# A change to a kernel

A Trainium2 kernel in raw Bass. Each change is traced through the code before it is run; then its result is given, and at the end why.

## The inputs

From the reference program:

~~~python
D_MODEL = 1024
BATCH = 1
SEQ = 512
DEPTH = 2
DEC_BATCH = 8
DEC_SEQ = 8
PAST_LEN = 1024
PAGE_SIZE = 128
N_A = DEPTH // 2
N_B = DEPTH - N_A
DN_HEADS = 6
DN_DK = 128
DN_DV = 128
DN_CONV = 4
DN_CHUNK = 64
DN_QKV = DN_HEADS * (2 * DN_DK + DN_DV)
DN_WIDTH = DN_HEADS * DN_DV
SB_HEADS = 12
SB_DH = 64
SB_WIDTH = SB_HEADS * SB_DH
SB_BIAS_INIT = -9.0
Q_BLOCK = 128
N_MEM = 256
MEM_HEADS = 4
MEM_DH = 64
MEM_WIDTH = MEM_HEADS * MEM_DH
D_FF = 2816
FFN_CONV = 3
EPS = 1e-6
A_DN_COLS = DN_QKV + DN_WIDTH + 2 * DN_HEADS
A_IN_COLS = A_DN_COLS + MEM_WIDTH
A_MIX = DN_WIDTH + MEM_WIDTH
B_IN_COLS = SB_WIDTH + MEM_WIDTH
B_MIX = SB_WIDTH + MEM_WIDTH
kernel_name = "yoco_deltanet_stickbreaking_decoder_step"
~~~

The reference program's inputs, by name, type and shape:

~~~text
x_prompt: float32 [1, 512, 1024]
x_sample: float32 [8, 8, 1024]
mem_prompt: float32 [1, 256, 1024]
cache_k: float32 [80, 128, 12, 64]
cache_v: float32 [80, 128, 12, 64]
page_table: int32 [8, 8]
cache_mem_k: float32 [2, 8, 256, 4, 64]
cache_mem_v: float32 [2, 8, 256, 4, 64]
state_dn: float32 [1, 8, 6, 128, 128]
state_dn_conv: float32 [1, 8, 3, 2304]
state_ffn_conv: float32 [2, 8, 2, 5632]
norm_mix_pre: float32 [2, 1024]
norm_mix_post: float32 [2, 1024]
norm_ffn_pre: float32 [2, 1024]
norm_ffn_post: float32 [2, 1024]
w_in_a: float32 [1, 1024, 3340]
w_out_a: float32 [1, 1024, 1024]
dn_conv_w: float32 [1, 4, 2304]
dn_a_log: float32 [1, 6]
dn_dt_bias: float32 [1, 6]
dn_o_gain: float32 [1, 128]
kv_norm: float32 [1024]
w_kv: float32 [1024, 1536]
w_in_b: float32 [1, 1024, 1024]
w_out_b: float32 [1, 1024, 1024]
sb_bias: float32 [1, 12]
mem_norm: float32 [2, 1024]
w_mem_kv: float32 [2, 1024, 512]
ffn_w_up: float32 [2, 1024, 5632]
ffn_conv_w: float32 [2, 3, 5632]
ffn_conv_b: float32 [2, 5632]
ffn_w_down: float32 [2, 2816, 1024]
~~~

## The kernel

This version passes the check below. Parts that the changes do not touch are left out, as marked.

~~~python
from contextlib import ExitStack
import numpy as np
import concourse.bass as bass
from concourse import mybir
from concourse.alu_op_type import AluOpType as ALU
ACT = mybir.ActivationFunctionType
F32 = mybir.dt.float32
F32R = mybir.dt.float32r
I32 = mybir.dt.int32
AX_X = mybir.AxisListType.X
P = 128
D_MODEL = 1024
KD = D_MODEL // P
SEQ = 512
DEC_B, DEC_T = 8, 8
NS = DEC_B * DEC_T
NT = SEQ + NS
HALF = NT // 2
DN_H = 6
# ... lines 20 to 23 left out
SBC = SB_H * DH // P
MEMC = 2
N_MEM = 256
# ... lines 27 to 32 left out
NEG = -1.0e30
EPS = 1e-6
EXP_LN = "natural_log_exp_and_others"
SILU, GELU = "silu_and_others", "gelu_apprx_tanh_and_others"
NCH = SEQ // P
KVR = SBC * NT + NCH * SBC * P + SBC * P
ARENA = (QKV + DN_H + 2 * KD) * NT + KVR
# ... lines 40 to 45 stand in the diff
    def mark(self, name):
        assert self.names[self.next % self.n] == name, (name, self.names[self.next % self.n])
        self.next += 1
        return 1
    def at(self, name, turn=0):
        return (turn + 1) * self.n + self.names.index(name) + 1
    def skip(self, eng, turn, *names):
        for name in names:
            self.mark(name)
        before = self.at(names[0], turn) - 1
        if before:
            eng.wait_ge(self.sem, before)
        eng.sem_inc(self.sem, len(names))
# ... lines 59 to 62 left out
def constants():
    s, t = np.arange(P)[:, None], np.arange(P)[None, :]
    same8 = s // 8 == t // 8
    f = lambda m: m.astype(np.float32)
    neg = lambda m: np.where(m, 0.0, NEG).astype(np.float32)
# ... lines 68 to 74 stand in the diff
    pick = f(np.array([[[2 * block_of(k, r // 32)[1] + r % 16 // 8 == h for h in range(SB_H)] for k in range(2)]
                       for r in range(P)])).reshape(P, -1)
    sb = np.concatenate([f(s >= t), neg(s < t), np.zeros((P, SEQ - P), np.float32), new, pick], 1)
    return common, dn, sb
# ... lines 79 to 101 left out
def build(nc, d):
    with ExitStack() as ctx:
        def sb(name, *shape, dt=F32):
            return ctx.enter_context(nc.sbuf_tensor(name, list(shape), dt))
        def sem(name):
            return ctx.enter_context(nc.semaphore(name))
        PB = ctx.enter_context(nc.psum_tensor("PB", [P, 8, 512], F32))
        hT = sb("hT", P, KD, NT)
        at = nc.sbuf_base
        arena = sb("arena", P, ARENA)
        BIG, MIX, XN = (QKV + DN_H), (QKV + DN_H) + KD, (QKV + DN_H) + 2 * KD
        big = arena[:, 0:BIG * NT]
        allv = arena[:, 0:CH * NT].rearrange("p (c n) -> p c n", n=NT)
        mixT, xnT = allv[:, BIG:MIX, :], allv[:, MIX:XN, :]
        ring = sb("ring", P, 2, SLOT)
        kvr = arena[:, XN * NT:ARENA]
        mb_at = nc.sbuf_base
        membuf = sb("membuf", P, 4 * SLOT)
        wparts = nc.alloc_sbuf_tensor_at("wparts", [P, 2, 2, SLOT], F32R, offset=mb_at)
        mkv = sb("mkv", P, 2, 2, 2, N_MEM)
        mq = sb("mq", P, MEMC, NT)
# ... lines 123 to 129 stand in the diff
        cstate = sb("cstate", P, 2 * FF * DEC_B * 2)
        cnew = sb("cnew", P, 2 * FF * (DEC_B + 1) * 2)
        stats = sb("stats", P, 5 * NT)
        rstd, rstd_in, sqsum, sqone, sqtwo = (stats[:, i * NT:(i + 1) * NT] for i in range(5))
        vstage = (sqsum, sqone)
        wba = sb("wba", P, KD, 2 * DN_H)
        tok = sb("tok", P, 9, NCH + 1, DN_H)
        small = sb("small", P, 52)
        memx = sb("memx", P, N_MEM)
        sbias = sb("sbias", P, 2)
# ... lines 140 to 147 stand in the diff
        pick = pconst[:, P + SEQ + SETS * NS:P + SEQ + SETS * NS + 2 * SB_H].rearrange("p (k h) -> p k h", k=2)
        CSB = P + SEQ + SETS * NS + 2 * SB_H
        sq = allv[:, BIG - 2:BIG, :]
        A, R = slice(0, KD), slice(MIX, XN)
        M, U, Z = slice(BIG, MIX), slice(KD, 2 * KD), slice(2 * KD, BIG)
        PLACE = {"in_a": (Z, R, M), "out_a": (M, R, M), "k": (U, R, M), "in_b": (A, Z, A), "out_b": (M, R, M)}
        for layer in range(2):
            PLACE[f"up{layer}"] = (M, R, M)
            PLACE[f"down{layer}"] = (slice(0, FF), slice(FF, 2 * FF), slice(0, FF))
# ... lines 157 to 162 left out
        PLACE = {n: (allv[:, x, :], parts[h.start, h.stop], parts[lo.start, lo.stop]) for n, (x, h, lo) in PLACE.items()}
# ... lines 164 to 206 left out
        def store(eng, out, src):
            eng.dma_start(out, src).then_inc(stored, 16)
            n_stored[0] += 16
        class Own:
            def __init__(self, s):
                self.sem, self.value = s, 0
            def inc(self):
                self.value += 1
                return 1
        dv, ac, po = Own(dve_own), Own(act_own), Own(pool_own)
# ... lines 217 to 234 left out
        (qn, kn, eg, ktk, vb, wk, gamT, LT, Tm, TT, M1, BT, WTn, qdec, Sst) = (tile6(i) for i in range(15))
        sqq, sqk, rq, rk = Tm, TT, M1, BT
        bigv = big[:, :].rearrange("p (c n) -> p c n", n=NT)
        ug, ib = vb, wk
# ... lines 239 to 244 stand in the diff
                 for a in (LT, WTn, kn)]
# ... lines 246 to 259 stand in the diff
                if l < n - 1:
                    pe += f"x{l}_1 "
                pe += f"xt{l}_1 "
            pe += "wt0 wt1 "
            if sample:
                pe += "sv0 sv1 nt0 nt1 o0 o1 sa0 sb0 sa1 sb1 os0 os1 "
# ... lines 266 to 288 stand in the diff
        dn_p = steps("dn", dn_table(LEVELS, False))
        dn_s = steps("dns", dn_table(LEVELS_S, True))
        s8_in, s8_out = sem("s8_in"), sem("s8_out")
        mem_slot = [membuf[:, x * SLOT:(x + 1) * SLOT] for x in range(4)]
        MEM_SLOTS = [0, 1, 0, 1, 2, 3, 0, 1]
        MEM_TURN = [1, 1, 2, 2, 1, 1, 3, 3]
        rcm = small[:, 48:50]
# ... lines 296 to 316 left out
        def act_exp(act, dst, n, last):
            last.then_inc(ac.sem, ac.inc())
            act.wait_ge(ac.sem, ac.value)
            nc.scalar.activation(dst[:, 0:n], dst[:, 0:n], ACT.Exp, scale=-0.5).then_inc(rstd_ready, 1)
# ... lines 321 to 328 left out
        def mem_unit(pe, n, bank_):
            layer, value, w = n // 4, (n % 2, n % 4 // 2)[n // 4], mem_slot[MEM_SLOTS[n]]
# ... lines 331 to 339 left out
        def dve_mem_key(dve, dst, bank_):
            nc.vector.tensor_tensor(dst, PB[:, bank_, 0:N_MEM], rstd[:, 0:N_MEM], ALU.mult).then_inc(mem_out, 1)
# ... lines 342 to 369 left out
        def act_scaled(act, name, k, m, dst, part=None):
# ... lines 371 to 401 left out
        def x_lo_half(dve, name, b, c):
            _, h, lo = PLACE[name]
# ... lines 404 to 407 left out
        def act_x_of(act, name, c):
            _, h, _ = PLACE[name]
# ... lines 410 to 425 left out
        def act_pre(act, name, after, b, c):
            _, h, _ = PLACE[name]
# ... lines 428 to 520 left out
        def act_xhi(act, name, ready, chunks=None):
            x, h, _ = PLACE[name]
# ... lines 523 to 527 left out
        def x_lo(eng, ops, name, chunks=None):
# ... lines 529 to 532 left out
        def products(pe, name, dst, k, c, block, start, stop):
            _, h, lo = PLACE[name]
# ... lines 535 to 542 left out
        def products_half(pe, name, dst, k, c, block, b, start, stop):
            _, h, lo = PLACE[name]
# ... lines 545 to 677 left out
        def dve_normed(dve, name, u, dst, scale=None):
# ... lines 679 to 908 left out
        def dve_tokens(dve):
# ... lines 910 to 947 left out
            dve.wait_ge(dv.sem, dv.value)
# ... lines 949 to 951 left out
        def dve_sums(dve):
# ... lines 953 to 958 left out
            last.then_inc(dv.sem, dv.inc())
            dve.wait_ge(dv.sem, dv.value)
# ... lines 961 to 973 left out
        def dn_pe(pe, s, c, before, levels, T, sample):
# ... lines 975 to 978 left out
            bs, bt = before
            pe.wait_ge(bs["dve"].sem, bs["dve"].at("s5", bt))
            wait("pool", "ug")
# ... lines 982 to 984 left out
            for g in G:
                wait("act", f"sq{g}")
                if g:
                    pe.wait_ge(mem_out, NCH + 1 if sample else bt + 2)
# ... lines 989 to 991 left out
            wait("pool", "ib")
# ... lines 993 to 995 left out
            def kk(g):
# ... lines 997 to 1000 left out
                last.then_inc(S_, mark(f"kk{g}"))
            def kq(g):
# ... lines 1003 to 1006 left out
                last.then_inc(S_, mark(f"kq{g}"))
            def kt(g):
                wait("act", f"eg{g}")
                for h in range(3):
                    last = nc.tensor.transpose(bank(6 + g, T, P)[:, h, :], kn[:, 3 * g + h, 0:T], ident)
# ... lines 1012 to 1049 stand in the diff
                        last = nc.tensor.matmul(bank(4 + g, T, T)[:, h - 3 * g, :], M1[0:T, h, 0:T], TT[0:T, h, 0:T],
# ... lines 1051 to 1057 stand in the diff
                                            start=True, stop=True)
                last.then_inc(S_, mark(f"wt{g}"))
            if not sample:
                for g in G:
                    wait("act", f"wt{g}")
                    for h in range(3 * g, 3 * g + 3):
                        dst = bank(2 + g)[:, h - 3 * g, :]
                        nc.tensor.matmul(dst, TT[:, h, :], vb[:, h, :], start=True, stop=False)
                        last = nc.tensor.matmul(dst, WTn[:, h, :], Sst[:, h, :], start=False, stop=True)
                    last.then_inc(S_, mark(f"vn{g}"))
                wait("pool", "qd")
                for g in G:
                    wait("act", f"vn{g}")
                    for h in range(3 * g, 3 * g + 3):
                        dst = bank(4 + g)[:, h - 3 * g, :]
# ... lines 1073 to 1075 left out
                for g in G:
                    wait("dve", f"wk{g}")
# ... lines 1078 to 1081 left out
                for g in G:
                    wait("act", f"os{g}")
                    nc.tensor.matmul(bank(g), ones, heads(osq, g), start=True, stop=True).then_inc(S_, mark(f"os{g}"))
                return
            mem_of = lambda n, bank_: (pe.wait_ge(mem_scaled, n + 1), mem_unit(pe, n, bank_))
            wait("dve", "vb1")
            mem_of(4, 6)
            wait("pool", "qd")
            pe.wait_ge(s8_in, 16 * DN_H)
            for g in G:
                wait("act", f"wt{g}")
                for h in range(3 * g, 3 * g + 3):
                    dst = bank(4 + g)[:, h - 3 * g, :]
# ... lines 1095 to 1129 left out
        def dn_act(act, s, c, before, levels, T, sample, cols):
# ... lines 1131 to 1133 left out
            bs, bt = before
            act.wait_ge(bs["pe"].sem, bs["pe"].at("os1", bt))
            act.wait_ge(bs["dve"].sem, bs["dve"].at("on1", bt))
# ... lines 1137 to 1146 left out
                nc.scalar.activation(f, f, ACT.Exp, scale=-0.5).then_inc(S_, mark(f"r{g}"))
            for g in G:
                wait("dve", f"ga{g}2")
# ... lines 1150 to 1162 stand in the diff
                    nc.scalar.activation(heads(WTn, g, P, T), bank(g, P, T), ACT.Copy, scale=-1.0).then_inc(S_, mark(f"wt{g}"))
                for g in G:
                    wait("pe", f"vn{g}")
                    nc.scalar.activation(heads(vnew, g, T, P), bank(2 + g, T, P), ACT.Copy).then_inc(S_, mark(f"vn{g}"))
            else:
                for g in G:
                    wait("pe", f"wt{g}")
                    nc.scalar.activation(qdec[:, 3 * g:3 * g + 3, T:], bank(g, P, T), ACT.Copy,
                                         scale=-1.0).then_inc(S_, mark(f"wt{g}"))
                for g in G:
                    wait("pe", f"sv{g}")
                    nc.scalar.activation(heads(Tm, g), bank(4 + g), ACT.Copy).then_inc(S_, mark(f"nt{g}"))
# ... lines 1175 to 1177 left out
                for g in G:
                    wait("pe", f"nt{g}")
                    nc.scalar.activation(heads(vnew, g, T, P), bank(2 + g, T, P), ACT.Copy).then_inc(S_, mark(f"vn{g}"))
            for g in G:
                wait("pe", f"o{g}")
                nc.scalar.activation(heads(osq, g, P, T), bank(4 + g, P, T), ACT.Square).then_inc(S_, mark(f"os{g}"))
# ... lines 1184 to 1187 left out
            for g in G:
                wait("act", f"ol{g}")
                nc.scalar.activation(heads(ro, g, P, T), heads(ro, g, P, T), ACT.Exp, scale=-0.5).then_inc(S_, mark(f"or{g}"))
        def dn_dve(dve, s, c, before, levels, T, sample, cols, out):
# ... lines 1192 to 1194 left out
            bs, bt = before
            dve.wait_ge(bs["pe"].sem, bs["pe"].at("os1", bt))
# ... lines 1197 to 1199 left out
            def qn_(g):
                wait("act", f"r{g}")
                dve.wait_ge(bs["dve"].sem, bs["dve"].at("oz1", bt))
                nc.vector.scalar_tensor_tensor(out=heads(qn, g, P, T), in0=cols(0, g), scalar=float(P) ** -0.5,
                                               in1=heads(rq, g, P, T), op0=ALU.mult, op1=ALU.mult).then_inc(S_, mark(f"qn{g}"))
            def kn_(g):
                wait("act", f"r{g}")
                nc.vector.tensor_tensor(heads(kn, g, P, T), cols(1, g), heads(rk, g, P, T), ALU.mult).then_inc(S_, mark(f"kn{g}"))
            def lt(g):
# ... lines 1209 to 1222 stand in the diff
            def at(g):
                wait("pe", f"kq{g}")
                nc.vector.tensor_tensor(heads(gamT, g, T, T), bank(2 * g + 1, T, T), heads(gamT, g, T, T), ALU.mult).then_inc(S_, mark(f"at{g}"))
            def kd(g):
                wait("pe", f"kt{g}")
                nc.vector.tensor_tensor(heads(ktk, g, T, P), bank(6 + g, T, P), bc(5, g), ALU.mult).then_inc(S_, mark(f"kd{g}"))
                nc.vector.tensor_tensor(heads(wk, g, T, P), bank(6 + g, T, P), bc(6, g), ALU.mult).then_inc(S_, mark(f"wk{g}"))
            for g in G:
                wait("pe", f"gb{g}")
                for h in range(3):
# ... lines 1233 to 1255 stand in the diff
                    wait("pe", f"s{g}")
                    nc.vector.scalar_tensor_tensor(out=Sst[:, h, :], in0=Sst[:, h, :], scalar=eg[:, h, T - 1:T],
                                                   in1=bank(6 + g)[:, h % 3, :], op0=ALU.mult, op1=ALU.add).then_inc(S_, mark(f"s{h}"))
            def on(g):
                wait("act", f"or{g}")
                nc.vector.scalar_tensor_tensor(out=heads(qn, g, P, T), in0=bank(4 + g, P, T), scalar=ogain,
                                               in1=heads(ro, g, P, T), op0=ALU.mult, op1=ALU.mult).then_inc(S_, mark(f"on{g}"))
            def oz(g):
                wait("dve", f"on{g}")
                nc.vector.tensor_tensor(out(g), heads(qn, g, P, T), cols(3, g), ALU.mult).then_inc(S_, mark(f"oz{g}"))
            def vm(h):
                wait("act", f"vn{h // 3}")
                if h >= 3:
                    wait("pe", f"sb{h - 3}")
                nc.vector.tensor_tensor(vmask[h % 3], vnew[0:T, h, :].unsqueeze(1).to_broadcast([T, 4, P]),
                                        mask4.unsqueeze(2).to_broadcast([T, 4, P]), ALU.mult).then_inc(S_, mark(f"vm{h}"))
            def sn(h):
                wait("pe", f"sb{h}")
                wait("pool", f"sd{h}")
                b0 = (6, 0)[h % 2]
                nc.vector.tensor_tensor(S8[h], S8[h], PB[:, b0:b0 + 2, :].rearrange("p a (b n) -> p (a b) n", n=P),
                                        ALU.add).then_inc(S_, mark(f"sn{h}"))
# ... lines 1278 to 1289 left out
        def dn_pool(pool, s, c, before, levels, T, sample, vcols):
# ... lines 1291 to 1293 left out
            bs, bt = before
# ... lines 1295 to 1298 left out
            pool.wait_ge(bs["pe"].sem, bs["pe"].at("vn1", bt))
            cum = (cum8 if sample else cumT)[0:T, 0:T]
            def six(m, i):
                return (m.unsqueeze(1).to_broadcast([T, DN_H, T]), tile_of(i, T, ct, 0, DN_H).unsqueeze(2).to_broadcast([T, DN_H, T]))
            a, b = six(cum, 1)
            nc.gpsimd.tensor_tensor(ug[0:T, :, 0:T], a, b, ALU.mult).then_inc(S_, mark("ug"))
# ... lines 1305 to 1318 stand in the diff
            wait("act", "eg1")
            wait("dve", "qn1")
            nc.gpsimd.tensor_tensor(qdec[:, :, 0:T], qn[:, :, 0:T], eg[:, :, 0:T], ALU.mult).then_inc(S_, mark("qd"))
            if not sample:
# ... lines 1323 to 1325 left out
            for h in range(DN_H):
                wait("pe", f"sv{h // 3}")
                nc.gpsimd.tensor_tensor(S8[h], S8[h], eg[:, h, DEC_T - 1:T:DEC_T].unsqueeze(2).to_broadcast([P, DEC_B, P]),
                                        ALU.mult).then_inc(S_, mark(f"sd{h}"))
        def dn_cols(c):
            def f(part, g):
                r = bigv[:, DN_H * part + 3 * g:DN_H * part + 3 * g + 3, :]
                return r[:, :, SEQ:NT] if isinstance(c, int) else r[:, :, bass.ds(c * P, P)]
            return f
        def dn_pairs(c):
            def f(g):
                r = bigv[:, 0:2 * DN_H, SEQ:NT] if isinstance(c, int) else bigv[:, 0:2 * DN_H, bass.ds(c * P, P)]
                return r.rearrange("p (a h) n -> p a h n", a=2)[:, :, 3 * g:3 * g + 3, :]
            return f
        def dn_run(eng, e, fn, extra, after=lambda i, value: None):
            eng.sem_inc(dn_p[e].sem, dn_p[e].n)
            eng.sem_inc(dn_s[e].sem, dn_s[e].n)
            with eng.Fori(0, NCH // 2) as i:
                for value in range(2):
                    c = 2 * i + value
                    fn(eng, dn_p, c, (dn_p, 2 * i + (value - 1)), LEVELS, P, False, *extra(c))
                    after(i, value)
            fn(eng, dn_s, NCH, (dn_p, NCH - 1), LEVELS_S, NS, True, *extra(NCH))
        def pe_mem_kv(pe, i, value):
            pe.wait_ge(mem_scaled, 2 * i + (value + 1))
            mem_unit(pe, value, 3)
        def dve_mem_kv(dve, i, value):
            dve.wait_ge(mem_done, 2 * i + (value + 1))
            if value == 0:
                dve_mem_key(dve, mkv[:, 0, 0, bass.ds(i, 1), :].rearrange("p a n -> p (a n)"), 3)
            else:
                for t in range(2):
                    last = nc.vector.tensor_scalar(mkv[:, 0, 1, t, bass.ds(i * P, P)], PB[:, 3, t * P:(t + 1) * P],
                                                   rcm[:, t:t + 1], None, ALU.mult)
                last.then_inc(mem_out, 1)
        def pool_mem_kv(pool, i, value):
            pool.wait_ge(mem_w[value], 16 * i + 16)
            pool_mem_w(pool, value, mem_slot[value], 0)
        xs_ = xflat
        prob = [xs_[:, i * 1024:(i + 1) * 1024].rearrange("p (h m) -> p h m", h=4) for i in range(2)]
        probT = [xs_[:, i * 1024:(i + 1) * 1024].rearrange("p (x t) -> p x t", x=8) for i in range(2, 4)]
        vmax, vsum, vrec = ([small[:, o_:o_ + 4], small[:, o_ + 13:o_ + 17]] for o_ in (20, 24, 28))
# ... lines 1368 to 1447 left out
        def act_mem(act, layer):
            def exped(t):
# ... lines 1450 to 1452 left out
                for h in range(4 if t < NCH else 2):
                    src = (PB[:, 2 * (t % 2) + h // 2, (h % 2) * N_MEM:(h % 2 + 1) * N_MEM] if t < NCH
# ... lines 1455 to 1485 left out
            for e in range(2):
                for f in range(MEMC):
                    h = 2 * f + e
                    src = PB[64 * e:64 * e + 64, 6, :].rearrange("p (g f b x) -> p g f b x", g=2, f=MEMC, b=4)
# ... lines 1490 to 1737 left out
                                 ACT.Copy).then_inc(S.sem, S.mark("t0"))
            act.wait_ge(st["pe"].sem, st["pe"].at("t2", k))
            nc.scalar.activation(wT[0:NS, PAGES, :], PB[0:NS, 6, P:2 * P], ACT.Copy).then_inc(S.sem, S.mark("t2"))
        def act_set_m(act, k):
# ... lines 1742 to 1744 left out
            for e in range(2):
                half = slice(64 * e, 64 * e + 64)
                for bb in range(2):
                    x = 16 * bb + 8 * e
                    src = PB[half, 6, (2 + bb) * P:(3 + bb) * P]
                    if k % 3 == 1:
                        dst = mixT[half, f0:f0 + 2, SEQ:NT].rearrange("p f (r b t) -> p r b f t", b=2, t=DEC_T)[
                            :, pair:pair + 2, bb, :, :]
                        src = src.rearrange("p (r f x) -> p r f x", r=2, x=32)[:, :, :, x:x + DEC_T]
                    else:
                        dst = mixT[half, 0:4, SEQ + (2 * pair + bb) * DEC_T:SEQ + (2 * pair + bb + 1) * DEC_T]
                        src = src.rearrange("p (f x) -> p f x", x=32)[:, :, x:x + DEC_T]
# ... lines 1757 to 1940 left out
        def pool_queries(pool):
# ... lines 1942 to 1944 left out
            for e in range(2):
                half = slice(64 * e, 64 * e + 64)
                for bb in range(2):
                    src = mixT[half, 0:SBC, SEQ:NT].rearrange("p f (r b t) -> p r b f t", b=2, t=DEC_T)
# ... lines 1949 to 1992 left out
        def _(pe):
# ... lines 1994 to 2023 left out
        def _(act):
# ... lines 2025 to 2073 left out
        def _(dve):
# ... lines 2075 to 2087 left out
            for u in range(QKV, QKV + DN_H):
                dve_normed(dve, "in_a", u, bigv[:, u, :])
            dve_tokens(dve)
            dve_normed(dve, "in_a", QKV + DN_H, mq[:, 0, :], DH ** -0.5)
            dve_sums(dve)
            dve_normed(dve, "in_a", QKV + DN_H + 1, mq[:, 1, :], DH ** -0.5)
            dve.wait_ge(tk_pe, 3)
            nc.vector.tensor_copy(rcm, PB[:, 6, 0:2 * P:P]).then_inc(tk_dve, 1)
            dve.wait_ge(z_gated, DN_H)
            dve.wait_ge(gated, 2 + QKV)
            dn_run(dve, "dve", dn_dve, lambda c: (dn_cols(c), (lambda g: mixT[:, 3 * g:3 * g + 3, SEQ:NT]) if isinstance(c, int)
                                                 else (lambda g: mixT[:, 3 * g:3 * g + 3, bass.ds(c * P, P)])),
                   lambda i, value: dve_mem_kv(dve, i, value))
            dve_mem(dve, 0)
            dve_lo(dve, "out_a", 0, 0)
            x_lo(dve, nc.vector, "out_a")
            dve_lo(dve, "out_a", 0, 1)
            dve_out(dve, "out_a", "mix_post0", "up0")
            for layer in range(2):
# ... lines 2107 to 2120 left out
        def _(pool):
# ... lines 2122 to 2137 left out
            nc.gpsimd.memset(Sst[:, :, :], 0.0).then_inc(po.sem, po.inc())
            for x in range(2):
                pool.wait_ge(po.sem, po.value)
                nc.gpsimd.tensor_copy(mask4[32 * x:32 * x + 32, :],
                                      same8[32 * x:32 * x + 32, 32 * x:32 * x + 32:DEC_T]).then_inc(po.sem, po.inc())
            pool.wait_ge(po.sem, po.value)
            pool.wait_ge(tk_dve, 5)
            pool.wait_ge(unit_done, UNIT0["out_a"])
            dn_run(pool, "pool", dn_pool, lambda c: ((bigv[:, 2 * DN_H:3 * DN_H, SEQ:NT] if isinstance(c, int)
                                                      else bigv[:, 2 * DN_H:3 * DN_H, bass.ds(c * P, P)]),),
                   lambda i, value: pool_mem_kv(pool, i, value))
            pool.wait_ge(dn_s["dve"].sem, dn_s["dve"].at("oz1"))
            pool_mem(pool, 0)
            for layer in range(2):
                if layer:
                    pool.dma_start(pconst[:, 0:CSB], d["c_sb"]).then_inc(consts_b, 16)
                    pool.wait_ge(evacuated, UNIT0["in_b"] + UNITS["in_b"])
# ... lines 2155 to 2172 left out
        def _(sp):
            def load(s, dst, src):
                sp.dma_start(dst, src).then_inc(s, 16)
# ... lines 2176 to 2200 left out
            def feed(name, first=0, count=None):
                n = UNITS[name] if count is None else count
                def pair(i, first):
                    u0, s0 = UNIT0[name] + first, SPLIT0[name] + first
                    for k in range(2):
                        sp.wait_ge(lo_ready, 2 * i + (s0 + k - 1))
                        r = 2 * i + (u0 + k)
                        src = d["w8"][r] if isinstance(r, int) else d["w8"][bass.ds(r, 1), :, :].rearrange("a p n -> p (a n)")
                        sp.dma_start(ring[:, k, :], src).then_inc(w_full[k], 16)
# ... lines 2210 to 2288 left out
def kernel(**inputs):
# ... lines 2290 to 2360 left out
    mkv = r["o_mkv"].reshape(P, 2, 2, 2, N_MEM)
# ... lines 2362 to 2368 left out
~~~

## The check

Each version is built for the chip and then run in the instruction-level simulator with its race detector on. The run must end, and the outputs must be finite and agree with the reference within bounds. A version can fail by a data race, a semaphore race, a deadlock, NaN or inf, wrong values, a read of memory that it has not written, or a refusal by the build. The simulator fills memory that was never written with NaN and refuses most reads of bytes that still belong to an earlier tile.

## Change 1, to the kernel above

~~~diff
--- before.py
+++ after.py
@@ -40,6 +40,7 @@
 CH = ARENA // NT
 LEVELS = 7
 LEVELS_S = 3
+DN_CONST = 8 * P + 6 * 32
 class Steps:
     def __init__(self, sem, names):
         self.sem, self.names, self.n, self.next = sem, names, len(names), 0
@@ -68,7 +69,9 @@
     levels = [f((s >> (l + 1) == t >> (l + 1)) & (((t >> l) & 1) == 1) & (((s >> l) & 1) == 0))
               for l in range(LEVELS)]
     common = np.concatenate([np.ones((P, P), np.float32), f(s == t)], 1)
-    dn = np.concatenate(levels + [f(s <= t), neg(s <= t), f(same8 & (s <= t)), neg(same8 & (s <= t)), f(same8)], 1)
+    small = [m[:, 0:32] + m[:, 32:64] + m[:, 64:96] + m[:, 96:P] for m in levels[0:5] + [f(s == t)]]
+    small[0] = -small[0]
+    dn = np.concatenate(levels[5:] + [f(s // 32 == t // 32)] + small + [f(s <= t), neg(s <= t), f(same8 & (s <= t)), neg(same8 & (s <= t)), f(same8)], 1)
     row, col = np.arange(P)[:, None, None], np.arange(NS)[None, None, :]
     batch = np.array([[2 * block_of(k, r // 32)[0] + r % 32 // 16 for k in range(SETS)] for r in range(P)])[:, :, None]
     new = neg((col // DEC_T == batch) & (col % DEC_T < row % DEC_T)).reshape(P, -1)
@@ -123,7 +126,7 @@
         qmblk = sb("qmblk", P, MEMC, DEC_B, 4 * DEC_T)
         qblk = sb("qblk", P, SBC, DEC_B, QC)
         common = sb("common", P, 2 * P)
-        pconst = sb("pconst", P, 12 * P)
+        pconst = sb("pconst", P, DN_CONST)
         gains = sb("gains", P, len(GAINS), KD)
         dnw = sb("dnw", P, QKV, DN_TAPS)
         ffw = sb("ffw", P, 2, 2 * FF, FF_TAPS + 1)
@@ -140,8 +143,10 @@
         biash = sb("biash", P, SB_H)
         pages = sb("pages", 1, DEC_B * PAGES, dt=I32)
         ones, ident = common[:, 0:P], common[:, P:2 * P]
-        levelm = [pconst[:, l * P:(l + 1) * P] for l in range(LEVELS)]
-        cumT, maskT, cum8, mask8, same8 = (pconst[:, (LEVELS + i) * P:(LEVELS + i + 1) * P] for i in range(5))
+        levelm = {5: pconst[:, 0:P], 6: pconst[:, P:2 * P]}
+        block4 = pconst[:, 2 * P:3 * P]
+        small_m = pconst[:, 3 * P:3 * P + 6 * 32].rearrange("p (l n) -> p l n", l=6)
+        cumT, maskT, cum8, mask8, same8 = (pconst[:, 3 * P + 6 * 32 + i * P:3 * P + 6 * 32 + (i + 1) * P] for i in range(5))
         suffix = pconst[:, 0:P]
         strict = pconst[:, P:P + SEQ]
         strict8 = pconst[:, P + SEQ:P + SEQ + SETS * NS]
@@ -239,6 +244,10 @@
         vst = WTn
         vnew, osq, ro = BT, M1, Tm
         S8 = [bigv[:, 8 * x:8 * x + 8, c * P:(c + 1) * P] for c in range(3) for x in range(2)]
+        LTb = Tm.rearrange("p h n -> p (h n)")[:, 0:192].rearrange("p (h n) -> p h n", h=DN_H)
+        BTb = TT.rearrange("p h n -> p (h n)").rearrange("p (g l h n) -> p g l h n", g=2, l=4, h=3)
+        TXb = M1.rearrange("p h n -> p (h n)")[:, 0:384].rearrange("p (g x h n) -> p g x h n", g=2, x=2, h=3)
+        M1b = M1.rearrange("p h n -> p (h n)")[:, 384:576].rearrange("p (h n) -> p h n", h=DN_H)
         qw = qdec.rearrange("p h (x b t) -> p h b x t", x=2, b=DEC_B)
         mask4 = small[0:NS, 44:48]
         vmask = [a[0:NS, :, :].rearrange("p h n -> p (h n)")[:, 0:512].rearrange("p (b n) -> p b n", b=4)
@@ -246,14 +255,22 @@
         G = range(2)
         def heads(a, g, rows=P, T=P):
             return a[0:rows, 3 * g:3 * g + 3, 0:T]
+        def heads_b(a, g, T=P):
+            return a[0:T, 3 * g:3 * g + 3, :]
+        def bank_b(b, T=P, x=0):
+            return PB[0:T, b, 96 * x:96 * x + 96].rearrange("p (h n) -> p h n", h=3)
         def bank(b, rows=P, T=P):
             return PB[0:rows, b, 0:3 * P].rearrange("p (h n) -> p h n", h=3)[:, :, 0:T]
         def steps(prefix, table):
             return {e: Steps(sem(f"{prefix}_{e}"), names.split()) for e, names in table.items()}
         def dn_table(n, sample):
-            pe = "gb0 gb1 ss0 ss1 bb0 bb1 kk0 kq0 kk1 kt0 kt1 kq1 vt0 t00 vt1 t01 "
+            pe = "gb0 gb1 ss0 ss1 bb0 bb1 kk0 kq0 kk1 kt0 kt1 kq1 "
             for l in range(1, n):
                 pe += f"m{l}_0 m{l}_1 "
+                if l <= 4:
+                    pe += f"x{l}_0 x{l}_1 "
+                    pe += "vt0 vt1 " if l == 1 else ""
+                    continue
                 if l < n - 1:
                     pe += f"x{l}_0 "
                 pe += f"xt{l}_0 "
@@ -266,23 +283,28 @@
                 pe += " ".join(f"sa{h} sb{h}" for h in range(2, DN_H))
             else:
                 pe += "vn0 vn1 o0 o1 s0 s1 os0 os1"
-            act = "sq0 sq1 l0 r0 l1 r1 ga0 ga1 eg0 eg1 t00 t01 "
+            act = "sq0 sq1 l0 r0 l1 r1 ga0 ga1 eg0 eg1 "
             act += " ".join(f"m{l}_{g}" for l in range(1, n) for g in G) + " "
             act += "wt0 wt1 nt0 nt1 vn0 vn1 " if sample else "wt0 wt1 vn0 vn1 "
             act += "os0 os1 ol0 ol1 or0 or1"
-            dve = "ga00 ga01 ga02 ga10 ga11 ga12 kn0 qn0 kn1 lt0 lb0 qn1 lt1 lb1 tt00 tt01 vb0 at0 vb1 at1 "
+            dve = "ga00 ga01 ga02 ga10 ga11 ga12 kn0 qn0 kn1 lt0 lc0 qn1 lt1 lc1 tt00 tt01 at0 at1 "
             for l in range(1, n):
                 for g in G:
-                    if l < n - 1:
+                    if l <= 4:
                         dve += f"x{l}_{g} "
-                    dve += f"xt{l}_{g} "
-                if l <= 2:
-                    dve += f"kd{l - 1} wk{l - 1} "
+                    else:
+                        dve += f"x{l}_{g} xt{l}_{g} " if l < n - 1 else f"xt{l}_{g} "
+                if sample:
+                    dve += f"vb{l - 1} kd{l - 1} wk{l - 1} "
+                else:
+                    dve += {1: "lb0 lb1 ", 2: "vb0 vb1 ", 4: "em0 em1 et0 et1 ", 5: "kd0 wk0 kd1 wk1 "}.get(l, "")
+            if sample:
+                dve += "et0 et1 "
             if sample:
                 dve += "vm0 vm1 vm2 sn0 vm3 sn1 vm4 sn2 vm5 sn3 on0 on1 sn4 oz0 sn5 oz1"
             else:
                 dve += "s0 s1 s2 s3 s4 s5 on0 on1 oz0 oz1"
-            pool = "ug ib vst bt0_0 bt0_1 bt1_0 bt1_1 " + " ".join(f"bt{l}" for l in range(2, n)) + " qd"
+            pool = "ug ib vst bt1_0 bt1_1 bt2_0 bt2_1 " + ("" if sample else "bt5 bt6 ") + "qd"
             if sample:
                 pool += " " + " ".join(f"sd{h}" for h in range(DN_H))
             return dict(pe=pe, act=act, dve=dve, pool=pool)
@@ -1012,38 +1034,50 @@
                 last.then_inc(S_, mark(f"kt{g}"))
             def vt(g):
                 wait("pool", "vst")
-                wait("dve", f"lb{g}")
+                wait("dve", f"lc{g}" if sample else f"lb{g}")
                 for h in range(3):
                     last = nc.tensor.transpose(bank(4 + g, T, P)[:, h, :], vst[:, 3 * g + h, 0:T], ident)
                 last.then_inc(S_, mark(f"vt{g}"))
-            def t0(g):
-                wait("dve", f"tt0{g}")
+            def blocks(out, left, right):
                 for h in range(3):
-                    last = nc.tensor.transpose(bank(2 * g, T, T)[:, h, :], TT[0:T, 3 * g + h, 0:T], ident[0:T, 0:T])
-                last.then_inc(S_, mark(f"t0{g}"))
-            for step, g in ((kk, 0), (kq, 0), (kk, 1), (kt, 0), (kt, 1), (kq, 1), (vt, 0), (t0, 0), (vt, 1), (t0, 1)):
+                    for i in range(T // 32):
+                        b = slice(32 * i, 32 * i + 32)
+                        last = nc.tensor.matmul(out[b, h, :], left[b, h, :], right[b, h, :], start=True, stop=True)
+                return last
+            for step, g in ((kk, 0), (kq, 0), (kk, 1), (kt, 0), (kt, 1), (kq, 1)):
                 step(g)
             for l in range(1, levels):
-                if l > 1:
-                    wait("pool", f"bt{l}")
+                if l <= 4:
+                    for g in G:
+                        wait("pool", f"bt{min(l, 2)}_{g}")
+                        wait("dve", f"tt0{g}" if l == 1 else f"x{l - 1}_{g}")
+                        blocks(bank_b(2 * g, T), BTb[0:T, g, l - 1, :, :], TXb[0:T, g, 0, :, :]).then_inc(S_, mark(f"m{l}_{g}"))
+                    for g in G:
+                        wait("act", f"m{l}_{g}")
+                        if l == 1:
+                            wait("dve", f"at{g}")
+                        if l < levels - 1:
+                            blocks(bank_b(2 * g + 1, T), TXb[0:T, g, 1, :, :], heads_b(M1b, g, T))
+                        blocks(bank_b(2 * g + 1, T, 1), heads_b(M1b, g, T), TXb[0:T, g, 1, :, :]).then_inc(S_, mark(f"x{l}_{g}"))
+                    if l == 1:
+                        vt(0)
+                        vt(1)
+                    continue
+                wait("pool", f"bt{l}")
                 for g in G:
-                    if l == 1:
-                        wait("pool", f"bt1_{g}")
-                        wait("act", f"t0{g}")
-                        if g:
-                            wait("dve", "at0")
-                    else:
-                        wait("dve", f"x{l - 1}_{g}")
+                    wait("dve", f"em{g}" if l == 5 else f"x{l - 1}_{g}")
                     for h in range(3 * g, 3 * g + 3):
-                        last = nc.tensor.matmul(bank(g, T, T)[:, h - 3 * g, :], BT[0:T, h, 0:T], Tm[0:T, h, 0:T],
+                        last = nc.tensor.matmul(bank(2 * g, T, T)[:, h - 3 * g, :], BT[0:T, h, 0:T], Tm[0:T, h, 0:T],
                                                 start=True, stop=True)
                     last.then_inc(S_, mark(f"m{l}_{g}"))
                 for g in G:
                     wait("act", f"m{l}_{g}")
-                    wait("dve", f"at{g}" if l == 1 else f"xt{l - 1}_{g}")
+                    wait("dve", f"et{g}" if l == 5 else f"xt{l - 1}_{g}")
+                    if l == 5:
+                        wait("dve", f"vb{g}")
                     if l < levels - 1:
                         for h in range(3 * g, 3 * g + 3):
-                            last = nc.tensor.matmul(bank(2 + g, T, T)[:, h - 3 * g, :], TT[0:T, h, 0:T], M1[0:T, h, 0:T],
+                            last = nc.tensor.matmul(bank(2 * g + 1, T, T)[:, h - 3 * g, :], TT[0:T, h, 0:T], M1[0:T, h, 0:T],
                                                     start=True, stop=True)
                         last.then_inc(S_, mark(f"x{l}_{g}"))
                     for h in range(3 * g, 3 * g + 3):
@@ -1051,7 +1085,7 @@
                                                 start=True, stop=True)
                     last.then_inc(S_, mark(f"xt{l}_{g}"))
             for g in G:
-                wait("dve", f"xt{levels - 1}_{g}")
+                wait("dve", f"et{g}" if sample else f"xt{levels - 1}_{g}")
                 wait("dve", f"wk{g}")
                 for h in range(3):
                     last = nc.tensor.matmul(bank(g, P, T)[:, h, :], wk[0:T, 3 * g + h, :], TT[0:T, 3 * g + h, 0:T],
@@ -1150,13 +1184,14 @@
                 nc.scalar.activation(heads(gamT, g, T, T), heads(gamT, g, T, T), ACT.Exp).then_inc(S_, mark(f"ga{g}"))
             for g in G:
                 nc.scalar.activation(heads(eg, g, P, T), bank(6 + g, P, T), ACT.Exp).then_inc(S_, mark(f"eg{g}"))
-            for g in G:
-                wait("pe", f"t0{g}")
-                nc.scalar.activation(heads(Tm, g, T, T), bank(2 * g, T, T), ACT.Copy).then_inc(S_, mark(f"t0{g}"))
             for l in range(1, levels):
                 for g in G:
                     wait("pe", f"m{l}_{g}")
-                    nc.scalar.activation(heads(M1, g, T, T), bank(g, T, T), ACT.Copy).then_inc(S_, mark(f"m{l}_{g}"))
+                    if l <= 4:
+                        dst, src = heads_b(M1b, g, T), bank_b(2 * g, T)
+                    else:
+                        dst, src = heads(M1, g, T, T), bank(2 * g, T, T)
+                    nc.scalar.activation(dst, src, ACT.Copy).then_inc(S_, mark(f"m{l}_{g}"))
             if not sample:
                 for g in G:
                     wait("pe", f"wt{g}")
@@ -1209,14 +1244,35 @@
                 wait("pe", f"kk{g}")
                 wait("act", f"ga{g}")
                 nc.vector.tensor_tensor(heads(LT, g, T, T), bank(2 * g, T, T), heads(gamT, g, T, T), ALU.mult).then_inc(S_, mark(f"lt{g}"))
-            def lb(g):
+            def lc(g):
                 wait("pe", f"bb{g}")
                 wait("dve", f"lt{g}")
+                for i in range(T // 32):
+                    b = slice(32 * i, 32 * i + 32)
+                    last = nc.vector.tensor_tensor(LTb[b, 3 * g:3 * g + 3, :], heads(LT, g, T, T)[b, :, b],
+                                                   bank(4 + g, T, T)[b, :, b], ALU.mult)
+                last.then_inc(S_, mark(f"lc{g}"))
+            def lb(g):
+                wait("dve", f"lc{g}")
                 nc.vector.tensor_tensor(heads(LT, g, T, T), heads(LT, g, T, T), bank(4 + g, T, T), ALU.mult).then_inc(S_, mark(f"lb{g}"))
             def tt0(g):
-                wait("pool", f"bt0_{g}")
-                nc.vector.tensor_tensor(heads(TT, g, T, T), ident[0:T, 0:T].unsqueeze(1).to_broadcast([T, 3, T]),
-                                        heads(M1, g, T, T), ALU.subtract).then_inc(S_, mark(f"tt0{g}"))
+                wait("dve", f"lc{g}")
+                tx = TXb[0:T, g, :, :, :]
+                nc.vector.tensor_tensor(tx[:, 1, :, :], heads_b(LTb, g, T), small_m[0:T, 0, :].unsqueeze(1).to_broadcast([T, 3, 32]),
+                                        ALU.mult).then_inc(dv.sem, dv.inc())
+                dve.wait_ge(dv.sem, dv.value)
+                nc.vector.tensor_tensor(tx[:, 1, :, :], tx[:, 1, :, :], small_m[0:T, 5, :].unsqueeze(1).to_broadcast([T, 3, 32]),
+                                        ALU.add).then_inc(dv.sem, dv.inc())
+                dve.wait_ge(dv.sem, dv.value)
+                nc.vector.transpose(tx[:, 0, :, :].rearrange("p h n -> p (h n)"),
+                                    tx[:, 1, :, :].rearrange("p h n -> p (h n)")).then_inc(S_, mark(f"tt0{g}"))
+            def full(name, dst, x, g):
+                wait("dve", f"x{4 if not sample else levels - 1}_{g}")
+                n = T // 32
+                nc.vector.tensor_tensor(heads(dst, g, T, T).rearrange("p h (j n) -> p h j n", j=n),
+                                        TXb[0:T, g, x, :, :].unsqueeze(2).to_broadcast([T, 3, n, 32]),
+                                        block4[0:T, 0:T].rearrange("p (j n) -> p j n", j=n).unsqueeze(1).to_broadcast([T, 3, n, 32]),
+                                        ALU.mult).then_inc(S_, mark(f"{name}{g}"))
             def vb_(g):
                 wait("pe", f"vt{g}")
                 nc.vector.tensor_tensor(heads(vb, g, T, P), bank(4 + g, T, P), bc(0, g), ALU.mult).then_inc(S_, mark(f"vb{g}"))
@@ -1233,23 +1289,47 @@
                     nc.vector.scalar_tensor_tensor(out=gamT[0:T, 3 * g + h, 0:T], in0=bank(6 + g, T, T)[:, h, :],
                                                    scalar=tile_of(4, T, ct, 3 * g + h, 3 * g + h + 1),
                                                    in1=mask, op0=ALU.add, op1=ALU.add).then_inc(S_, mark(f"ga{g}{h}"))
-            for step, g in ((kn_, 0), (qn_, 0), (kn_, 1), (lt, 0), (lb, 0), (qn_, 1), (lt, 1), (lb, 1), (tt0, 0), (tt0, 1),
-                            (vb_, 0), (at, 0), (vb_, 1), (at, 1)):
+            for step, g in ((kn_, 0), (qn_, 0), (kn_, 1), (lt, 0), (lc, 0), (qn_, 1), (lt, 1), (lc, 1), (tt0, 0), (tt0, 1),
+                            (at, 0), (at, 1)):
                 step(g)
             for l in range(1, levels):
                 for g in G:
+                    if l <= 4:
+                        x0 = int(l == levels - 1)
+                        tx = TXb[0:T, g, x0:, :, :]
+                        wait("pe", f"x{l}_{g}")
+                        wait("dve", f"tt0{g}" if l == 1 else f"x{l - 1}_{g}")
+                        nc.vector.tensor_tensor(tx, tx, PB[0:T, 2 * g + 1, 96 * x0:192].rearrange("p (x h n) -> p x h n", x=2 - x0, h=3),
+                                                ALU.subtract).then_inc(S_, mark(f"x{l}_{g}"))
+                        continue
                     if l < levels - 1:
                         wait("pe", f"x{l}_{g}")
-                        if l > 1:
-                            wait("dve", f"x{l - 1}_{g}")
-                        nc.vector.tensor_tensor(heads(Tm, g, T, T), heads(Tm, g, T, T), bank(2 + g, T, T),
+                        wait("dve", f"em{g}")
+                        nc.vector.tensor_tensor(heads(Tm, g, T, T), heads(Tm, g, T, T), bank(2 * g + 1, T, T),
                                                 ALU.subtract).then_inc(S_, mark(f"x{l}_{g}"))
                     wait("pe", f"xt{l}_{g}")
-                    wait("dve", f"tt0{g}" if l == 1 else f"xt{l - 1}_{g}")
+                    wait("dve", f"et{g}" if l == 5 else f"xt{l - 1}_{g}")
                     nc.vector.tensor_tensor(heads(TT, g, T, T), heads(TT, g, T, T), bank(4 + g, T, T),
                                             ALU.subtract).then_inc(S_, mark(f"xt{l}_{g}"))
-                if l <= 2:
+                if sample:
+                    vb_(l - 1)
                     kd(l - 1)
+                elif l == 1:
+                    lb(0)
+                    lb(1)
+                elif l == 2:
+                    vb_(0)
+                    vb_(1)
+                elif l == 4:
+                    for name, dst, x in (("em", Tm, 0), ("et", TT, 1)):
+                        for g in G:
+                            full(name, dst, x, g)
+                elif l == 5:
+                    kd(0)
+                    kd(1)
+            if sample:
+                for g in G:
+                    full("et", TT, 1, g)
             if not sample:
                 for h in range(DN_H):
                     g = h // 3
@@ -1305,14 +1385,16 @@
             a, b = six(ident[0:T, 0:T], 0)
             nc.gpsimd.tensor_tensor(ib[0:T, :, 0:T], a, b, ALU.mult).then_inc(S_, mark("ib"))
             nc.gpsimd.tensor_copy(vst[:, :, 0:T], vcols).then_inc(S_, mark("vst"))
-            for l in range(2):
+            for l, n in ((1, 1), (2, min(levels - 2, 3))):
                 for g in G:
-                    wait("dve", f"lb{g}")
-                    nc.gpsimd.tensor_tensor(heads((M1, BT)[l], g, T, T), heads(LT, g, T, T),
-                                            levelm[l][0:T, 0:T].unsqueeze(1).to_broadcast([T, 3, T]),
+                    wait("dve", f"lc{g}")
+                    nc.gpsimd.tensor_tensor(BTb[0:T, g, l - 1:l - 1 + n, :, :], heads_b(LTb, g, T).unsqueeze(1).to_broadcast([T, n, 3, 32]),
+                                            small_m[0:T, l:l + n, :].unsqueeze(2).to_broadcast([T, n, 3, 32]),
                                             ALU.mult).then_inc(S_, mark(f"bt{l}_{g}"))
-            for l in range(2, levels):
-                wait("pe", f"m{l - 1}_1")
+            for l in range(5, levels):
+                wait("dve", "lb1")
+                if l == 6:
+                    wait("pe", "m5_1")
                 nc.gpsimd.tensor_tensor(BT[0:T, :, 0:T], LT[0:T, :, 0:T],
                                         levelm[l][0:T, 0:T].unsqueeze(1).to_broadcast([T, DN_H, T]),
                                         ALU.mult).then_inc(S_, mark(f"bt{l}"))
~~~

### Trace

1. The diff in order.
- Constants: `DN_CONST = 8*P + 6*32` = 1216 columns. `dn` becomes levels 5 and 6, a block mask, six 32-column masks, then five masks. `pconst` shrinks from 1536 to 1216, and its views move.
- Aliases: `LTb` in `Tm` (flat 0:192), `BTb` in `TT` (0:768), `TXb` in `M1` (0:384), `M1b` in `M1` (384:576). `heads_b` and `bank_b` are added.
- Tables: pe, act, dve and pool step lists are rewritten.
- PE: `t0` goes and `blocks` arrives. Levels 1 to 4 run on 32x32 blocks, levels 5 and 6 use banks 2g and 2g+1, and `vt` moves. `wt` waits on `et` in the sample.
- ACT: the `t0` copies go, and `m{l}` writes `M1b` for l<=4 and full `M1` afterwards.
- DVE: `lc`, a deferred `lb`, a new `tt0` that uses `dv.sem`, and `full` (`em`, `et`).
- Pool: `bt1_g` and `bt2_g` into `BTb`; `bt5` and `bt6` into `BT`.

2. Constant widths. `levels[5:]` is 2 masks, the block mask makes 3 (384 columns), 6*32 = 192 follow, and five masks add 640. The total is 1216 = `DN_CONST`. The view offsets 0, P, 2P, 3P and 3P+192 agree. For the later set, CSB = 128+512+SETS*64+24. SETS is in a left-out line, so it is not decided here.

3. Do marks follow the tables? PE for 7 levels, l=1: m1_0 m1_1 x1_0 x1_1 vt0 vt1. l=2..4: m, m, x, x. l=5: m5_0 m5_1 x5_0 xt5_0 x5_1 xt5_1. l=6: m6_0 m6_1 xt6_0 xt6_1. DVE: lb0 lb1 after l=1, vb0 vb1 after 2, em0 em1 et0 et1 after 4, kd0 wk0 kd1 wk1 after 5. Sample: vb0 kd0 wk0 after l=1, vb1 kd1 wk1 after l=2, then et0 et1. Pool for the prompt: bt1_0 bt1_1 bt2_0 bt2_1 bt5 bt6; the sample drops bt5 and bt6, as its range(5,3) is empty. All agree.

4. Is there a wait cycle? PE `vt` waits for `lb{g}`, which DVE issues after x1_1, and PE has already signalled x1_0 and x1_1. PE m5 waits for bt5, which waits for lb1. bt6 waits for m5_1. None points back.

5. Legality of `blocks`. `out[b]`, `left[b]` and `right[b]` start at partition 32i, so the tile is (32i, 32i), with starts 0, 32, 64 and 96. Do different row tiles share one bank? They do, but each writes its own quadrant; the Trainium skill on PSUM measures the collision for one bank x quadrant. `first_mm` likewise clears only its own quadrant, and each product is a single complete group. Closed.

6. Early alias reuse. `LTb` overwrites `sqq`; `lc` waits for `bb{g}`, after ss0 and ss1 on PE, whose matmuls complete in order. `tt0` overwrites `rq` in `M1`. It waits for `lc{g}`, whose count already includes qn0. Group 1 of `rq` starts at flat 384, outside `TXb`, and ACT m1 reaches `M1b` only after tt00, counted after qn1. `BTb[g]` covers exactly heads 3g..3g+2 of `TT`; `et{g}` writes them after x4_g, which follows m4_g. `em` overwrites `LTb` after x4_0, hence after PE m2_1 and pool bt2_1. These close.

7. Bytes written first: `lc` loops T//32 = 4 blocks (2 in the sample) and fills 32 columns of all three heads. `tt0` writes x=1, then transposes [T, 96] blockwise into x=0, a 32x32 block operation that VectorE supports. Nothing is unwritten.

8. Full-width `M1` at level 5. The write is ACT `heads(M1, g, T, T)`: for g=0, heads 0..2, flat 0:384. That is all of `TXb`, both groups. Who still reads `TXb`? DVE, in order em0, em1, et0, et1: em0 reads flat 0:96, em1 192:288, et0 96:192, et1 288:384.
ACT m5_0 waits only on `wait("pe", "m5_0")`. PE m5_0 waits for `bt5` and `wait("dve", "em0")`. `bt5` waits for `lb1`, far earlier. The em1 wait belongs to m5_1; the `et{g}` waits come after both m5 groups, guarding x5.
So after em0: PE runs three matmuls, m5_0 increments, and ACT writes `M1` flat 0:384, while em1, et0 and et1 may still be reading flat 192:288, 96:192 and 288:384. Could ACT be held elsewhere? Its loop holds only the PE wait between m4_1 and m5_0. Nothing orders this write after these three reads.
Timing does not rescue it: each `full` handles 384 fp32 elements per partition, about (384+151)/0.96 = 557 ns by the skill's VectorE two-tensor formula, so et1 ends roughly 1.7 us after em0. The first chunk meets this already. If the late read sees the overwritten bytes, `TT` becomes wrong too.

9. `tt0` semaphore in the loop. `dv.inc()` raises a Python integer at trace time, and `dve.wait_ge(dv.sem, dv.value)` holds a fixed number inside `eng.Fori(0, NCH // 2)`. With V before the loop, a trip adds 8 increments (2 chunks, 2 groups, 2 each), and the traced waits are V+1..V+8. On trip i=0 they work. On trip i=1 the semaphore is already V+8, so every wait passes at once, and the add reads `tx[:, 1]` with no effective wait on the multiply. The VectorE page warns that its DRAIN does not make a same-engine read-after-write safe. The other in-loop steps use `at(name, turn)` with a moving turn; this one does not. After the loop the sample's waits are 8 short of the real count as well. This is a second unordered access, met later.

10. Remaining banks. x1 into bank 2g+1 waits for `at{g}`. `vt` in bank 4+g follows lb (sample: lc). xt5 in bank 4+g waits for vb{g}. kt in 6+g is read by kd before the state products, which wait on wk. These close.

11. Weighing: step 8 lacks an ordering edge on every schedule, in chunk 0. Step 9 appears from loop trip 1. Both are memory accesses that nothing orders. The forecast is that the race detector reports an `M1`/`TXb` conflict between ScalarE and VectorE before any output is compared.

Verdict before the run: it fails with a data race (chance of passing: 4 in 100).

### Result

The version failed with a data race.

~~~text
RaceCondition: Single-core race (core 0)
WRITE(arena) without proper synchronization with prior op READ(arena) which is DVE instruction #268, but this WRITE is only synchronized with DVE instructions through #267.
Prior Instruction I-8952 : DVE TensorTensor wait:S[dn_dve]>=R[DVE_tmp_8949] out=[dt.float32@arena_set+24960:[[30336, 128], [1, 384]]] in=[dt.float32@arena_set+26304:[[30336, 128], [32, 3], [0, 4], [1, 32]], dt.float32@pconst_set+256:[[1216, 128], [0, 3], [1, 128]]] op=AluOpType.mult  update:S[dn_dve]++1
Current Instruction I-6871 : ACT Activation wait:S[dn_pe]>=R[Activation_tmp_6868] out=[dt.float32@arena_set+26112:[[30336, 128], [1, 384]]] in=[dt.float32@PB_set:[[4096, 128], [1, 384]], 0, 1, 0] func=ActivationFunctionType.Copy  update:S[dn_act]++1
  Fi
~~~

## Trying a fix

Step 8 found it. Instruction #268, I-8952, is `em1`: its input offset 26304 lies 192 past 26112, where ScalarE's 384-column `m5_0` write, I-6871, starts. That write is ordered only through #267, `em0`. ScalarE must wait for `et1`, the last `TXb` reader; step 9's fixed waits are mended as well.

~~~diff
--- before.py
+++ after.py
@@ -288,5 +288,5 @@
             act += "wt0 wt1 nt0 nt1 vn0 vn1 " if sample else "wt0 wt1 vn0 vn1 "
             act += "os0 os1 ol0 ol1 or0 or1"
-            dve = "ga00 ga01 ga02 ga10 ga11 ga12 kn0 qn0 kn1 lt0 lc0 qn1 lt1 lc1 tt00 tt01 at0 at1 "
+            dve = "ga00 ga01 ga02 ga10 ga11 ga12 kn0 qn0 kn1 lt0 lc0 qn1 lt1 lc1 tm0 ti0 tt00 tm1 ti1 tt01 at0 at1 "
             for l in range(1, n):
                 for g in G:
@@ -1191,4 +1191,5 @@
                         dst, src = heads_b(M1b, g, T), bank_b(2 * g, T)
                     else:
+                        wait("dve", "et1")
                         dst, src = heads(M1, g, T, T), bank(2 * g, T, T)
                     nc.scalar.activation(dst, src, ACT.Copy).then_inc(S_, mark(f"m{l}_{g}"))
@@ -1260,9 +1261,9 @@
                 tx = TXb[0:T, g, :, :, :]
                 nc.vector.tensor_tensor(tx[:, 1, :, :], heads_b(LTb, g, T), small_m[0:T, 0, :].unsqueeze(1).to_broadcast([T, 3, 32]),
-                                        ALU.mult).then_inc(dv.sem, dv.inc())
-                dve.wait_ge(dv.sem, dv.value)
+                                        ALU.mult).then_inc(S_, mark(f"tm{g}"))
+                wait("dve", f"tm{g}")
                 nc.vector.tensor_tensor(tx[:, 1, :, :], tx[:, 1, :, :], small_m[0:T, 5, :].unsqueeze(1).to_broadcast([T, 3, 32]),
-                                        ALU.add).then_inc(dv.sem, dv.inc())
-                dve.wait_ge(dv.sem, dv.value)
+                                        ALU.add).then_inc(S_, mark(f"ti{g}"))
+                wait("dve", f"ti{g}")
                 nc.vector.transpose(tx[:, 0, :, :].rearrange("p h n -> p (h n)"),
                                     tx[:, 1, :, :].rearrange("p h n -> p (h n)")).then_inc(S_, mark(f"tt0{g}"))
~~~

The `et1` wait puts all three late `TXb` reads before the first full `M1` write. No cycle arises, because `et1` needs only level 4. The names `tm` and `ti` stand in table order and give `tt0` waits that move with the turn, so `dv` keeps its true count after the loop. Four more counts per turn enter the VectorE semaphore. Left-out lines, later aliases and the sample path could still hide another fault; passing is the likelier outcome. Chance of passing: 77 in 100.

The patched version passed the check.

The run confirms that the two patched places together pass the check; neither was tested alone, and nothing ran on a chip. The patch cures the fault. The `et1` wait orders no more than the group 0 write needs, since that write covers both groups' `TXb`, and it gives up its overlap with `em1`, `et0` and `et1`. ScalarE's wait may also be indirect: an `et1` wait before PE's `m5_0` would also do.

## Why change 1 failed

A write must be ordered after every earlier reader of its bytes; the rule comes from the code and the message. Before the change T lay in `Tm` and `TT`, and PE order put the last matmul reads of `M1` ahead of each `m{l}`. The architecture page says engines run independently except for semaphores, so a chip could overwrite `TXb` before its late reads (not run).

The trace in hindsight. Step 8 decided the case and holds: it named the pair, and its ranges and times recount correctly.

Step 9's 8 increments per trip also recount. The first run stopped at the `M1` write, so that fault was never shown by a run. The patched version lacks it, because `tm` and `ti` are steps whose waits move with the turn.

Step 5 cites the measured bank x quadrant case. The same page quotes AWS against different row tiles in one bank at once. The patched version leaves `blocks` as it was, and a simulator pass does not settle that for a chip. Step 2 left CSB open on a left-out line.

To carry over. When compact tiles are packed into a buffer that a later step overwrites at full width per group, list every group's readers inside that range and check that the writer is ordered after each of them, by a wait of its own or through another engine. Also check that a wait inside a dynamic loop does not use a threshold fixed at trace time for an increment that every trip repeats, unless the semaphore is reset between trips.
